# A change to a kernel

A Trainium2 kernel in raw Bass. Each change is traced through the code before it is run; then its result is given, and at the end why.

## The inputs

From the reference program:

~~~python
D_MODEL = 1024
BATCH = 1
SEQ = 512
DEPTH = 2
A_GROUPS = 8
A_GROUP_DIM = 64
A_WIDTH = A_GROUPS * A_GROUP_DIM
A_CHUNK = 128
B_HEADS = 8
B_HEAD_DIM = 64
B_WIDTH = B_HEADS * B_HEAD_DIM
B_BRANCHES = ((128, 1), (512, 4), (2048, 16))
B_BLOCK = 128
C_HEADS = 4
C_DK = 128
C_DV = 256
C_GATE_RANK = 16
C_TAU = 16.0
C_CHUNK = 64
D_FF = 2816
CONV_W = 3
EPS = 1e-6
NEG = -1e30
N_EVEN = (DEPTH + 1) // 2
N_ODD = DEPTH // 2
EVEN_IN = 2 * A_WIDTH + 3 * B_WIDTH
ODD_IN = 2 * C_HEADS * C_DK + 2 * C_HEADS * C_DV + C_GATE_RANK
N_HEADS_ATTN = 8
HEAD_DIM = 64
N_KV_GROUPS = 2
HEADS_PER_GROUP = N_HEADS_ATTN // N_KV_GROUPS
D_ATTN = N_HEADS_ATTN * HEAD_DIM
D_KV = N_KV_GROUPS * HEAD_DIM
D_CONV = D_MODEL - D_ATTN
CONV_WIDTH = 3
CMP_BLOCK = 32
CMP_STRIDE = 16
CMP_OVERLAP = CMP_BLOCK // CMP_STRIDE
CMP_HIDDEN = 256
SEL_BLOCK = 64
SEL_RATIO = SEL_BLOCK // CMP_STRIDE
N_SELECT = 16
WINDOW = 512
Q_BLOCK = 128
ROPE_THETA = 500000.0
ROPE_DIM = HEAD_DIM // 4
NEG_INF = -1e30
def setup_inputs(seed=0):
    out = dict(first_inputs(seed))
    for name, value in second_inputs(seed + 1).items():
        if name != "x":
            out[name + "_2"] = value
    return out
def setup_inputs(seed=0):
    import zlib
    import numpy as np
    out = dict(_drawn_inputs(seed))
    spreads = {}
    factors = {'ev_a_ln_b': 8.0,
     'ev_q_g': 5.195,
     'ev_k_g': 4.489,
     'ffn_conv_b': 4.357,
     'cmp_pe_k_2': 8.0,
     'cmp_pe_v_2': 2.941,
     'ffn2_norm_post_2': 2.714}
    for name, (base, spread) in spreads.items():
        noise = np.random.default_rng([zlib.crc32(name.encode()), seed]).standard_normal(out[name].shape)
        drawn = base * np.exp(spread * noise) if base else spread * noise
        out[name] = __import__('jax').numpy.asarray(drawn.astype(out[name].dtype))
    for name, factor in factors.items():
        out[name] = (out[name] * factor).astype(out[name].dtype)
    return out
~~~

## The kernel

This version passes the check below. Parts that the changes do not touch are left out, as marked.

~~~python
from contextlib import ExitStack
import numpy as np
import concourse.bass as bass
from concourse import mybir
F32 = mybir.dt.float32
F32R = mybir.dt.float32r
I32 = mybir.dt.int32
ALU = mybir.AluOpType
ACT = mybir.ActivationFunctionType
AX = mybir.AxisListType
P = 128
T = 512
# ... lines 13 to 15 left out
FT = FF // P
FPAIRS = FT // 2
EPS = 1e-6
NEG = -1e30
CW = 256
HD = 64
CHUNK = KT * CW
RING = 4
# ... lines 24 to 26 left out
TT = T // P
N_NORMS = 10
N_POST = 6
PC = {}
def _columns():
    at = 0
# ... lines 33 to 35 left out
        PC[name] = at
        at += n
    return at
PCOLS = _columns()
# ... lines 40 to 47 left out
class Count:
# ... lines 49 to 53 left out
    def __call__(self, sem, k=1):
# ... lines 55 to 57 left out
    def skip(self, sem, k=1):
        self.n[id(sem)] = self.n.get(id(sem), 0) + k
    def loop(self, eng, trips, body):
        before, marks = dict(self.n), (self.chunk, self.group)
# ... lines 62 to 83 left out
class Core:
    def __init__(self, nc, ctx):
        self.nc = nc
        def at(name, shape, offset, dt=F32, parts=P):
            t = nc.alloc_sbuf_tensor_at(name, [parts, *shape], dt, offset=offset)
            n = -(-int(np.prod(shape)) * 4 // 32) * 32
            return t, offset + n
# ... lines 91 to 96 left out
        MH = o
        self.hid_hi, o = at("hid_hi", [FT, T], MH, F32R)
        ML = o
# ... lines 100 to 102 left out
        self.w_lo, _ = at("w_lo", [RING, KT, CW], RAW, F32R)
        self.w_hi, o = at("w_hi", [RING, KT, CW], o, F32R)
        self.rstd, o = at("rstd", [T], o)
        self.acc, o = at("acc", [2, T], o)
        SC = o
        self.sq, o = at("sq", [2, T], SC)
        VA = o
        self.val, o = at("val", [2, T], VA)
        self.diag, _ = at("diag", [TT, P], o)
        self.gate, o = at("gate", [2, T + 2], o)
        self.par, o = at("par", [PCOLS], o)
        self.ident, o = at("ident", [P], o)
        self.ones, o = at("ones", [P], o)
        self.blockones, o = at("blockones", [P], o)
        self.stat, o = at("stat", [64], o)
        self.col, o = at("col", [8], o)
# ... lines 119 to 121 left out
        self.y, _ = at("y", [KT, T], HH)
        M1, M2 = MH + 8 * T * 4, ML + 8 * T * 4
        self.ev_qk, _ = at("ev_qk", [8, T], M1)
        self.ev_u, _ = at("ev_u", [4, T], M1 + 16384)
        self.ev_mask, _ = at("ev_mask", [T], M1 + 24576)
        self.tri, _ = at("tri", [P], M1 + 26624)
        self.ev_vx, _ = at("ev_vx", [TT, 512], M2)
        self.ev_bs, _ = at("ev_bs", [4, P], M2 + 8192)
        self.ev_vtok, _ = at("ev_vtok", [TT, 512], M2 + 16384)
        self.ev_ws, _ = at("ev_ws", [8, P], M2 + 24576)
        self.ev_mix, _ = at("ev_mix", [4, T], ML + 8192)
        self.ev_p = [at(f"ev_p{i}", [2, T], o)[0] for i, o in enumerate((M2, M2 + 4096, M2 + 10240))]
        self.ev_pT, _ = at("ev_pT", [2, 2, T], HL)
        self.od_q, _ = at("od_q", [4, T], M1)
        self.od_k, _ = at("od_k", [4, T], M1 + 8192)
        self.od_b, _ = at("od_b", [T], M1 + 16384)
        self.od_e1, _ = at("od_e1", [T], M1 + 18432)
        self.od_e2, _ = at("od_e2", [T], M1 + 20480)
        self.od_e3, _ = at("od_e3", [T], M1 + 22528)
        self.od_s0, _ = at("od_s0", [4, CW], M1 + 24576)
        self.od_vtok, _ = at("od_vtok", [TT, 1024], M2)
        self.od_at, _ = at("od_at", [TT, P], M2 + 18432)
        self.od_ga, _ = at("od_ga", [T], M2 + 20480)
        self.od_reset, _ = at("od_reset", [T], M2 + 22528)
        self.od_wa, _ = at("od_wa", [512], M2 + 24576)
        self.od_mask, _ = at("od_mask", [P], M2 + 26624, I32)
        self.od_decays, _ = at("od_decays", [4, 8], M2 + 27648)
        self.od_kstoks, _ = at("od_kstoks", [4, T], ML + 8192)
        self.od_s1, _ = at("od_s1", [3, CW], MH + 12288)
        self.od_t1, _ = at("od_t1", [T], ML)
        self.od_t2, _ = at("od_t2", [T], ML + 2048)
        self.od_r, _ = at("od_r", [8, T], MH)
        self.b_q, _ = at("b_q", [4, T], M1)
        self.b_qr, _ = at("b_qr", [4, T], M1 + 8192)
        self.b_flat, _ = at("b_flat", [1024], M1 + 12288)
# ... lines 157 to 162 stand in the diff
        self.b_k, _ = at("b_k", [2, T], M1 + 24576)
        self.b_cmask0, _ = at("b_cmask0", [TT, 4, 32], M1 + 24576)
        self.b_r, _ = at("b_r", [2, 2, T], M2)
        self.b_a_hi, _ = at("b_a_hi", [2, 16 * 64], M2 + 8192, F32R)
        self.b_a_lo, _ = at("b_a_lo", [2, 16 * 64], M2 + 16384, F32R)
        self.b_p, _ = at("b_p", [3, 2, T], M2)
        self.b_pT, _ = at("b_pT", [2, 2, T], M2 + 12288)
        self.b_oT, _ = at("b_oT", [4, T], M2 + 20480)
        self.b_w2k, _ = at("b_w2k", [2, P], M2 + 24576)
        self.b_w2v, _ = at("b_w2v", [2, HD], M2 + 25600)
        self.b_hT, _ = at("b_hT", [2, 2, 4, 32], M2 + 26112)
        self.b_kc, _ = at("b_kc", [32], M2 + 28160)
# ... lines 175 to 188 stand in the diff
        self.b_cmask, _ = at("b_cmask", [TT, 4, 32], ML + 13312, F32R)
        self.ps = [nc.alloc_psum_tensor(f"main{i}", [P, 2, T], F32) for i in range(2)]
        self.mp = [nc.alloc_psum_tensor(f"misc{i}", [P, 2, T], F32) for i in range(2)]
        self.m = [self.mp[i // 2][:, i % 2, :] for i in range(4)]
        self.score_slot = {}
        self.result_slot = {}
        def sem(name):
            return ctx.enter_context(nc.semaphore(name))
# ... lines 197 to 216 left out
        self.acc_ready = sem("acc_ready")
# ... lines 218 to 274 left out
        self.b_masks_loaded = sem("b_masks_loaded")
# ... lines 276 to 295 left out
        self.half_sq = sem("half_sq")
        self.half_ssq = sem("half_ssq")
# ... lines 298 to 301 left out
        self.masks_turned = sem("masks_turned")
        self.half_spread = sem("half_spread")
        self.half_diag = sem("half_diag")
        self.a_cmp_norm = sem("a_cmp_norm")
        self.a_oT = sem("a_oT")
        self.a_copied = sem("a_copied")
# ... lines 308 to 313 stand in the diff
        self.a_cmp_sub = sem("a_cmp_sub")
        self.a_cmp_exp = sem("a_cmp_exp")
        self.a_gate_exp = sem("a_gate_exp")
        self.a_val = sem("a_val")
        self.diag_ready = sem("diag_ready")
        self.spread_ready = sem("spread_ready")
        self.rstd_copied = sem("rstd_copied")
# ... lines 321 to 341 left out
def chunk_products(pe, n, c, acc, hi, lo, nk, k0=0, start=True, stop=True, wait_k=None, mt=2, at={}):
# ... lines 343 to 360 left out
def token_products(pe, n, c, acc, at={}):
# ... lines 362 to 393 left out
def token_sums(pe, bank, ones, src, start, stop):
    for i in range(TT):
        last = pe.matmul(bank[:, i:i + 1], src[:, i * P:(i + 1) * P], ones[:, 0:1],
                         start=start and i == 0, stop=stop and i == TT - 1)
    return last
def sum_squares(pe, n, c):
    n.skip(c.acc_ready, 5)
    pe.wait_ge(c.acc_ready, n(c.acc_ready))
    token_sums(pe, c.m[0], c.ones, c.acc[:, 0, :], True, True).then_inc(c.ssq_ready, 1)
def spread(pe, n, c):
    for i in range(TT):
        pe.wait_ge(c.diag_ready, n(c.diag_ready))
        last = pe.matmul(c.m[1][:, i * P:(i + 1) * P], c.ones[:, :], c.diag[:, i, :], start=True, stop=True)
    last.then_inc(c.spread_ready, 1)
def norm_hooks(pe, n, c):
    return {1: lambda: sum_squares(pe, n, c), 3: lambda: spread(pe, n, c)}
def first_pair(pe, n, c, accs):
    slots = [n.chunk % RING, (n.chunk + 1) % RING]
# ... lines 412 to 459 left out
    for _ in range(k):
# ... lines 461 to 464 left out
def last_sums(pe, n, c):
    pe.wait_ge(c.p_sqb, n(c.p_sqb, 4))
    token_sums(pe, c.m[0], c.ones, c.sq[:, 1, :], False, True).then_inc(c.ssq_ready, 1)
# ... lines 468 to 472 left out
    chunk_products(pe, n, c, slot_after_extra(pe, n, c), c.h_hi, c.h_lo, KT, at={1: lambda: spread(pe, n, c)})
    chunk_products(pe, n, c, slot_after_extra(pe, n, c), c.h_hi, c.h_lo, KT)
    def pair(e, i):
        for _ in range(2):
# ... lines 477 to 482 left out
        acc = group_slot(pe, n, c)
# ... lines 484 to 492 left out
def out_tensor(pe, n, c):
    def two_groups(e, i):
        for _ in range(2):
            chunk_products(e, n, c, group_slot(e, n, c), c.hid_hi, c.hid_lo, KT)
    chunk_products(pe, n, c, group_slot(pe, n, c), c.hid_hi, c.hid_lo, KT, wait_k=c.hid_lo_done)
# ... lines 498 to 500 left out
def split_next(act, n, c):
    s = n.chunk % RING
    act.wait_ge(c.w_loaded[s], n(c.w_loaded[s], 16))
    act.activation(c.w_hi[:, s, :, :].rearrange("p k n -> p (k n)"), c.stage[:, s, :], ACT.Copy)\
        .then_inc(c.w_hi_done, 1)
    n.chunk += 1
def norm_std(act, n, c):
    act.wait_ge(c.ssq_ready, n(c.ssq_ready))
    act.activation(c.col[:, 0:4], c.m[0][:, 0:4], ACT.Sqrt, bias=c.eps, scale=1.0 / D).then_inc(c.std_ready, 1)
def norm_copy(act, n, c):
    n.skip(c.acc_ready, 2)
    norm_std(act, n, c)
    act.wait_ge(c.spread_ready, n(c.spread_ready))
    act.activation(c.rstd[:, :], c.m[1][:, :], ACT.Copy).then_inc(c.rstd_copied, 1)
def next_h_scalar(act, n, c, m, ready, norm):
    if ready is not None:
        act.wait_ge(ready, n(ready))
    for j in range(2):
        col = PC["norm"] + norm * 8
        act.activation(tile(c.h_hi, 2 * m + j), tile(c.x, 2 * m + j), ACT.Copy,
                       scale=c.par[:, bass.ds(col + 2 * m + j, 1)]).then_inc(c.h_hi_done, 1)
    act.wait_ge(c.acc_ready, n(c.acc_ready))
    carry(act, c, True)
    act.activation(c.sq[:, :, :], two(c.x, m), ACT.Square).then_inc(c.sq_ready, 1)
def ffn_in_scalar(act, n, c, conv):
    def pair(e, i, last=False):
        e.wait_ge(c.gate_ready, n(c.gate_ready))
        if conv is not None:
            for j in range(2):
                f = 2 * i + j
                col = PC["fcw"] + conv * FT * 3
                e.activation(c.sq[:, j, :], c.gate[:, j, 0:T], ACT.Identity,
                             bias=c.par[:, bass.ds(PC["fcb"] + conv * FT + f, 1)],
                             scale=c.par[:, bass.ds(col + f, 1)]).then_inc(c.conv_tap, 1)
            e.wait_ge(c.conv_sum, n(c.conv_sum, 4))
            e.activation(c.sq[:, :, :], c.sq[:, :, :], ACT.Silu).then_inc(c.act_ready, 1)
        else:
            e.activation(c.sq[:, :, :], c.gate[:, :, 2:], ACT.Silu).then_inc(c.act_ready, 1)
# ... lines 539 to 542 left out
        e.activation(two(c.hid_hi, i), c.val[:, :, :], ACT.Copy).then_inc(c.hid_hi_done, 1)
# ... lines 544 to 550 left out
def result_scalar(act, n, c, chunks, norm, post):
# ... lines 552 to 557 left out
    for m in range(4):
        for _ in range(chunks):
            split_next(act, n, c)
        acc = c.ps[(c.result_slot[post] + m) % 2]
        if m < 3:
# ... lines 563 to 566 left out
            act.activation(out[:, 0, :], acc[:, 0, :], ACT.Square).then_inc(c.p_sqa, 1)
            act.wait_ge(c.p_yg, n(c.p_yg))
            act.activation(out[:, 1, :], acc[:, 1, :], ACT.Square).then_inc(c.p_sqb, 1)
        else:
            act.wait_ge(c.bank0_done, n(c.bank0_done))
            act.wait_ge(c.p_add, n(c.p_add))
            act.activation(c.sq[:, 0, :], acc[:, 0, :], ACT.Square).then_inc(c.p_sqa, 1)
            act.activation(c.col[:, 4:5], c.eps, ACT.Sqrt)
            act.wait_ge(c.chunk_done, n.chunk - AHEAD)
            act.activation(c.sq[:, 1, :], acc[:, 1, :], ACT.Square).then_inc(c.p_sqb, 1)
# ... lines 577 to 581 left out
    for k in range(KT):
        act.wait_ge(c.x_ready, n(c.x_ready))
        col = PC["norm"] + norm * 8 + k
        act.activation(c.h_hi[:, k, :], c.x[:, k, :], ACT.Copy, scale=c.par[:, col:col + 1])\
            .then_inc(c.h_hi_done, 1)
        if k == 1:
            act.activation(c.acc[:, :, :], two(c.x, 0), ACT.Square).then_inc(c.sq_ready, 1)
        if k in (3, 5):
            act.activation((c.sq, c.val)[k // 4][:, :, :], two(c.x, k // 2), ACT.Square).then_inc(c.sq_ready, 1)
        if k == 7:
            act.wait_ge(c.acc_ready, n(c.acc_ready, 2))
            act.activation(c.sq[:, :, :], two(c.x, 3), ACT.Square).then_inc(c.sq_ready, 1)
# ... lines 594 to 602 left out
def norm_recip(dve, n, c):
    norm_diag(dve, n, c)
    n.skip(c.spread_ready)
    dve.wait_ge(c.rstd_copied, n(c.rstd_copied))
# ... lines 607 to 624 left out
    col = PC["norm"] + norm * 8
# ... lines 626 to 631 left out
def ffn_in_vector(dve, n, c, conv):
    rstd = over_tiles(c.rstd[:, :])
# ... lines 634 to 683 left out
        col = PC["post"] + post * 8 + 2 * m + b
        return dve.tensor_scalar(c.y[:, 2 * m + b, :], acc[:, b, :], c.par[:, col:col + 1], None, ALU.mult)
    for m in range(4):
        acc = c.ps[n.slot()]
# ... lines 688 to 724 left out
        col = PC["norm"] + norm * 8 + k
# ... lines 726 to 751 left out
def even_tensor(pe, n, c, norm):
# ... lines 753 to 757 left out
    def zv(at={}):
# ... lines 759 to 782 left out
    def scores(s):
# ... lines 784 to 793 left out
        for hh in range(2):
            rows = slice(HD * hh, HD * hh + HD)
# ... lines 796 to 800 left out
        for hh in range(2):
# ... lines 802 to 826 left out
    z(at=norm_hooks(pe, n, c))
# ... lines 828 to 830 left out
    z(at={4: row_sums})
# ... lines 832 to 848 left out
def even_scalar(act, n, c, norm, a, out):
# ... lines 850 to 870 left out
    def centred_squares():
        act.wait_ge(c.xn_ready, 1)
        act.wait_ge(c.head_done, n(c.head_done))
        for t in range(TT):
            last = act.activation(c.sq[:, t % 2, :], c.ev_vx[:, t, :], ACT.Square, bias=c.stat[:, 40 + t:41 + t],
                                  accum_out=c.stat[:, 44 + t:45 + t])
# ... lines 877 to 887 left out
    def exps(s):
        m, i = EV_STEPS[s]
        for hh in range(2):
# ... lines 891 to 893 left out
            act.activation(p, p, ACT.Exp, bias=c.stat[:, u:u + 1], scale=-1.0,
                           accum_out=c.stat[:, 48 + u:49 + u]).then_inc(c.exp_ready, 1)
    def copies(s):
        m, i = EV_STEPS[s]
        for hh in range(2):
# ... lines 899 to 940 left out
def even_vector(dve, n, c, norm):
    rstd = over_tiles(c.rstd[:, :])
# ... lines 943 to 990 left out
        col = PC["lng"] + m
# ... lines 992 to 1007 left out
        for hh in range(2):
# ... lines 1009 to 1018 left out
        for hh in range(2):
# ... lines 1020 to 1072 left out
def odd_tensor(pe, n, c, norm):
# ... lines 1074 to 1108 left out
    def output(h):
        pe.wait_ge(c.attn_masked, h + 1)
        pe.wait_ge(c.state_ready, (N_CH - 1) * (h + 1))
        for k in range(2):
            bank = c.m[1 + k]
# ... lines 1114 to 1123 left out
    def sums(h):
# ... lines 1125 to 1127 left out
        last.then_inc(c.half_ssq, 1)
# ... lines 1129 to 1135 left out
    def zv(at={}):
# ... lines 1137 to 1139 left out
    z(at={**norm_hooks(pe, n, c), 7: lambda: logits(0)})
    z()
    z(at={4: lambda: turn(0), 5: lambda: logits(1)})
# ... lines 1143 to 1145 left out
    z(at={2: lambda: sums(0), 5: lambda: spread_head(0)})
    zv({0: lambda: turn(3), 2: lambda: attn(1), 5: lambda: late_kv(1), 7: lambda: output(1)})
    z(at={2: lambda: sums(1), 5: lambda: spread_head(1)})
    zv({2: lambda: attn(2), 5: lambda: late_kv(2), 7: lambda: output(2)})
    z(at={2: lambda: sums(2), 4: lambda: spread_head(2), 5: lambda: attn(3), 7: lambda: late_kv(3)})
    z(at={1: lambda: output(3), 4: lambda: sums(3), 6: lambda: spread_head(3)})
    out_tensor(pe, n, c)
def odd_scalar(act, n, c, norm, a, out):
# ... lines 1154 to 1156 left out
    def decay(h):
        bias = c.par[:, PC["ba"] + h:PC["ba"] + h + 1]
        act.wait_ge(c.logit_ready, n(c.logit_ready))
        act.activation(c.od_t1[:, :], c.m[3][:, :], ACT.Abs, bias=bias).then_inc(c.abs_ready, 1)
        act.wait_ge(c.abs_ready, n(c.abs_ready))
        act.activation(c.od_t1[:, :], c.od_t1[:, :], ACT.Exp, scale=-1.0).then_inc(c.abs_ready, 1)
        act.wait_ge(c.abs_ready, n(c.abs_ready))
        act.activation(c.od_t1[:, :], c.od_t1[:, :], ACT.Ln, bias=c.one).then_inc(c.ln_ready, 1)
    def exps(h):
        act.wait_ge(c.decay_ready, n(c.decay_ready))
        act.activation(c.od_e1[:, :], c.od_b[:, :], ACT.Exp, scale=1.0 / TAU).then_inc(c.od_exp, 1)
        act.wait_ge(c.left_ready, n(c.left_ready))
        act.activation(c.od_e3[:, :], c.od_e3[:, :], ACT.Exp, scale=1.0 / TAU).then_inc(c.od_exp, 1)
        act.activation(c.od_e2[:, :], c.od_b[:, :], ACT.Exp, scale=-1.0 / TAU).then_inc(c.od_exp, 1)
    def keys(h):
        act.wait_ge(c.ks_turned, n(c.ks_turned))
        act.activation(c.od_kstoks[:, h, :], c.m[3][:, :], ACT.Copy).then_inc(c.kstok_ready, 1)
    def squares(h):
        act.wait_ge(c.o_copied, n(c.o_copied))
        act.activation(c.sq[:, :, :], head_out(c, h)[:, :, :], ACT.Square).then_inc(c.head_sq, 1)
    def std(h):
        act.wait_ge(c.half_ssq, n(c.half_ssq))
# ... lines 1179 to 1189 left out
    def high(h):
        act.wait_ge(c.mixed, n(c.mixed))
        act.activation(c.hid_hi[:, 2 * h:2 * h + 2, :], head_out(c, h)[:, :, :], ACT.Copy).then_inc(c.hid_hi_done, 1)
# ... lines 1193 to 1242 left out
def odd_vector(dve, n, c, norm):
# ... lines 1244 to 1256 left out
    def decay(h):
        dve.wait_ge(c.ln_ready, n(c.ln_ready))
        dve.tensor_scalar(c.od_t2[:, :], c.m[3][:, :], c.par[:, PC["ba"] + h:PC["ba"] + h + 1], 0.0,
                          ALU.add, ALU.min).then_inc(c.od_chain, 1)
# ... lines 1261 to 1287 left out
    def states(h, js):
        dve.wait_ge(c.kv_ready, n(c.kv_ready))
        for j in js:
            if j == 0:
                dve.tensor_copy(state(c, 1), kv_cell(c, 0)).then_inc(c.state_ready, 1)
            else:
                dve.wait_ge(c.state_ready, n(c.state_ready))
                dve.scalar_tensor_tensor(state(c, j + 1), state(c, j), c.od_decays[:, h, j:j + 1],
                                         kv_cell(c, j), ALU.mult, ALU.add).then_inc(c.state_ready, 1)
# ... lines 1297 to 1393 left out
STEPS = nsa_steps()
N_STEPS = len(STEPS)
EXPS = [2 * len(brs) for _, _, brs in STEPS]
def exps_until(s):
    return sum(EXPS[:s])
def group_starts(s):
    return s == 0 or STEPS[s][0] != STEPS[s - 1][0]
def group_ends(s):
# ... lines 1402 to 1410 stand in the diff
    def compressed(kv):
        acc = group_slot(pe, n, c)
        pe.wait_ge(c.a_lo_done, n(c.a_lo_done))
        for half in range(2):
# ... lines 1415 to 1448 left out
        for t in range(TT):
            last = pe.transpose(c.m[3][:, t * P:(t + 1) * P], c.b_kv[:, 1, t * P:(t + 1) * P], c.ident[:, :])
        last.then_inc(c.tok_ready, 1)
# ... lines 1452 to 1458 stand in the diff
    def gates_turn():
        pe.wait_ge(c.gates_taken, n(c.gates_taken))
# ... lines 1461 to 1464 left out
    def scores(s):
        i, m, brs = STEPS[s]
        w = (i + 1) * P
        bank = c.ps[(s + c.score_slot[l]) % 2]
# ... lines 1469 to 1484 stand in the diff
        for hh in range(2):
            pe.wait_ge(c.a_norm, 2 * (N_STEPS * l + s) + hh + 1)
            pe.wait_ge(c.a_copied, 50 * l + 2 * s + hh + 1)
            for t in range(len(brs) * (i + 1)):
                last = pe.transpose(c.m[hh][:, t * P:(t + 1) * P], c.b_p[:, s % 3, hh, t * P:(t + 1) * P],
                                    c.ident[:, :])
            last.then_inc(c.a_probT, 1)
    def values(s):
        i, m, brs = STEPS[s]
        pe.wait_ge(c.a_copied, 50 * l + 2 * s + 4)
        for r, br in enumerate(brs):
            for j in range(i + 1):
                t = r * (i + 1) + j
                for hh in range(2):
                    last = pe.matmul(c.m[2 + i % 2][HD * hh:HD * hh + HD, m * P:(m + 1) * P],
                                     c.b_va[:, br, j, hh, :], c.b_pT[:, s % 2, hh, t * P:(t + 1) * P],
                                     start=False, stop=group_ends(s) and r == len(brs) - 1 and j == i)
        if group_ends(s):
# ... lines 1503 to 1509 stand in the diff
                    rows = slice(HD * hh, HD * hh + HD)
                    pe.matmul(c.mp[1][:, hh, i * P + m * 32:i * P + (m + 1) * 32],
                              c.b_q[rows, m, i * P:(i + 1) * P], c.b_kc[rows, :],
                              start=i == 0 and m == 0, stop=False)
        for hh in range(2):
# ... lines 1515 to 1517 left out
    def compressed_prob_turn():
        pe.wait_ge(c.a_cmp_norm, l + 1)
        for hh in range(2):
# ... lines 1521 to 1523 left out
            last.then_inc(c.a_probT, 1)
    def compressed_values(i):
# ... lines 1526 to 1529 left out
        if i < 2:
            pe.wait_ge(c.a_oT, 4 * l + 2 - i)
        for m in range(4):
            for hh in range(2):
# ... lines 1534 to 1543 stand in the diff
            last = pe.matmul(c.m[2][:, i * P:(i + 1) * P], c.ones[:, :], c.diag[:, i, :], start=True, stop=True)
        last.then_inc(c.half_spread, 1)
    first_pair(pe, n, c, [group_slot(pe, n, c), extra_slot(n, c)])
    chunk_products(pe, n, c, slot_after_extra(pe, n, c), c.h_hi, c.h_lo, KT, at={1: lambda: spread(pe, n, c)})
# ... lines 1548 to 1568 left out
    z()
    rope_was_read()
    gates_turn()
# ... lines 1572 to 1581 stand in the diff
    c.score_slot[l] = n.slot()
# ... lines 1583 to 1591 stand in the diff
        if s >= 3:
            if group_starts(s - 3):
                compressed_values(STEPS[s - 3][0])
            values(s - 3)
    def half(acc, s, k0, start, stop, at={}):
        for k in range(k0, k0 + 4):
            if k in at:
                at[k]()
            for m in range(2):
                w = (c.w_hi[:, s, k, m * P:(m + 1) * P], c.w_lo[:, s, k, m * P:(m + 1) * P])
                r = (c.hid_hi[:, k, :], c.hid_lo[:, k, :])
                for j, (a, b) in enumerate(((1, 0), (0, 1), (0, 0))):
                    last = pe.matmul(acc[:, m, :], w[a], r[b], start=start and k == k0 and j == 0,
# ... lines 1605 to 1614 stand in the diff
            last = pe.matmul(c.m[1][:, i * P:(i + 1) * P], c.ones[:, :], c.diag[:, i, :], start=True, stop=True)
        last.then_inc(c.half_spread, 1)
    c.result_slot[post] = n.slot()
    slots = [n.chunk % RING, (n.chunk + 1) % RING]
# ... lines 1619 to 1627 stand in the diff
        half(accs[j], slots[j], 0, False, True, at=tile_done if j == 0 else {}).then_inc(c.chunk_done, 1)
        n.chunk += 1
    chunk_products(pe, n, c, group_slot(pe, n, c), c.hid_hi, c.hid_lo, KT)
# ... lines 1631 to 1655 stand in the diff
        act.wait_ge(c.tok_ready, n(c.tok_ready))
        act.activation(c.b_va[:, b, :, :, :], c.m[3][:, :].rearrange("p (t g d) -> p t g d", t=TT, g=2),
                       ACT.Copy).then_inc(c.tok_copied, 1)
# ... lines 1659 to 1678 left out
    trig(c.b_cos)
    rounded(0)
    split_next(act, n, c)
# ... lines 1682 to 1694 stand in the diff
        last = act.activation(c.b_kc[r, 0:N_CMP], c.m[3][r, g * N_CMP:(g + 1) * N_CMP], ACT.Copy)
# ... lines 1696 to 1701 stand in the diff
    for m in range(4):
        r = slice(32 * m, 32 * m + 32)
        last = act.activation(c.b_vbd[r, :, m, :], c.m[3][r, 0:P].rearrange("p (g d) -> p g d", g=2), ACT.Copy)
    last.then_inc(c.cmp_copied, 1)
    token_values(1)
    split_next(act, n, c)
    act.wait_ge(c.gates_turned, n(c.gates_turned))
# ... lines 1709 to 1716 stand in the diff
        act.wait_ge(c.a_probT, 50 * l + hh + 1)
        act.activation(c.b_pcT[:, hh, :], c.m[hh][:, :], ACT.Copy).then_inc(c.a_copied, 1)
    split_next(act, n, c)
    groups = 0
    half_done = n(c.half_done, 2)
    for s in range(N_STEPS + 4):
        if s >= 4 and group_ends(s - 4):
            i = STEPS[s - 4][0]
# ... lines 1725 to 1734 stand in the diff
            w = (i + 1) * P * len(brs)
            for hh in range(2):
                act.wait_ge(c.a_probT, 50 * l + 2 * s - 2 + hh + 1)
                act.activation(c.b_pT[:, (s - 2) % 2, hh, 0:w], c.m[hh][:, 0:w], ACT.Copy).then_inc(c.a_copied, 1)
# ... lines 1739 to 1766 stand in the diff
    act.wait_ge(c.half_ssq, n(c.half_ssq))
    act.activation(c.col[:, 0:4], c.m[0][:, 0:4], ACT.Sqrt, bias=c.eps, scale=1.0 / 512).then_inc(c.half_std, 1)
    for m in range(4):
        act.wait_ge(c.a_val, 4 * l + m + 1)
        act.activation(c.hid_hi[:, m, :], c.b_oT[:, m, :], ACT.Copy).then_inc(c.hid_hi_done, 1)
    n.skip(c.group_taken, 14)
    result_scalar(act, n, c, 1, norm, post)
def nsa_vector(dve, n, c, l, norm, post):
    def take(dst, scale=1.0, extra=False):
# ... lines 1776 to 1783 left out
    def step(ins):
        ins.then_inc(c.nsa_step, 1)
        dve.wait_ge(c.nsa_step, n(c.nsa_step))
# ... lines 1787 to 1796 left out
    def rope_k(b):
# ... lines 1798 to 1800 left out
        dve.tensor_tensor(c.b_ang[:, :], c.m[1][:, :], c.b_sin[:, :], ALU.mult).then_inc(c.rope_read, 1)
        dve.wait_ge(c.rope_read, n(c.rope_read))
        step(dve.tensor_tensor(k, k, c.b_ang[:, :], ALU.add))
# ... lines 1804 to 1810 stand in the diff
        dve.wait_ge(c.rope_read, n(c.rope_read))
        dve.wait_ge(c.nsa_step, n(c.nsa_step))
        q = c.b_qr[:, 2 * j:2 * j + 2, :]
        step(dve.tensor_tensor(q, q, c.val[:, :, :], ALU.add))
# ... lines 1815 to 1842 left out
    def hidden(kv):
        n.skip(c.chunk_done)
        dve.wait_ge(c.chunk_done, n(c.chunk_done))
        dve.tensor_copy(c.b_h[kv][0:BOTH, :], c.ps[n.slot()][0:BOTH, 0, 0:CW]).then_inc(c.group_taken, 1)
# ... lines 1847 to 1901 left out
    step(dve.tensor_reduce(cst, cells, AX.X, ALU.max, negate=True))
# ... lines 1903 to 1907 left out
    rows = c.b_cst[:, :, :].rearrange("p h (i m) -> p h i m", i=TT)
# ... lines 1909 to 1916 left out
    def shares(s):
        i, m, brs = STEPS[s]
        w = (i + 1) * P
        dve.wait_ge(c.a_prob, 64 * l + exps_until(s + 1))
        den = c.b_den[:, s % 4, :].rearrange("p (h b) -> p h b", h=2)[:, :, brs[0]:brs[-1] + 1]
        gate = c.b_g[:, i, 8 + 4 * m:12 + 4 * m].rearrange("p (h b) -> p h b", h=2)[:, :, brs[0]:brs[-1] + 1]
        step(dve.reciprocal(den, den))
# ... lines 1924 to 1960 stand in the diff
                                     c.hid_hi[:, 4 + m, :].bitcast(F32), ALU.mult, ALU.subtract)\
                .then_inc(c.hid_lo_done, 1)
    dve.wait_ge(c.half_std, n(c.half_std))
    step(dve.reciprocal(c.col[:, 0:4], c.col[:, 0:4]))
    for i in range(TT):
        last = dve.tensor_scalar(c.diag[:, i, :], c.ident[:, :], c.col[:, i:i + 1], None, ALU.mult)
# ... lines 1967 to 1979 left out
def build(nc, a, out, plan, n_chunks):
    ctx = ExitStack()
    with ctx:
# ... lines 1983 to 1992 left out
        def _(sp):
            n = Count()
            sp.dma_start(c.par[:, :], a["par"]).then_inc(c.params_loaded, 16)
# ... lines 1996 to 2035 left out
        def _(act):
# ... lines 2037 to 2039 left out
            act.dma_start(c.ones[:, :], a["ones"]).then_inc(c.ones_loaded, 16)
# ... lines 2041 to 2054 left out
def first_scalar(act, n, c, norm, a, out):
    for p in range(PARTS):
        act.wait_ge(c.w_part[p], 16)
        act.activation(c.w_hi[:, 0, 2 * p:2 * p + 2, :].rearrange("p k n -> p (k n)"),
                       c.stage[:, 0, p * PART:(p + 1) * PART], ACT.Copy).then_inc(c.part_hi, 1)
# ... lines 2060 to 2067 left out
    for m, t in enumerate((c.acc, c.sq, c.val, c.sq)):
        if m == 3:
            act.wait_ge(c.acc_ready, n(c.acc_ready, 2))
        act.activation(t[:, :, :], two(c.x, m), ACT.Square).then_inc(c.sq_ready, 1)
# ... lines 2072 to 2074 left out
        col = PC["norm"] + norm * 8 + k
# ... lines 2076 to 2108 left out
        after = 4 + 3 * (l + 1) if l == 0 else None
# ... lines 2110 to 2113 left out
def weight_chunks(w):
    rows, cols = w.shape
# ... lines 2116 to 2153 left out
def parameters(a):
    par = np.zeros((P, PCOLS), np.float32)
# ... lines 2156 to 2179 left out
def constants():
    p = np.arange(P)
    q, k = p[:, None], p[None, :]
    dist = q - np.arange(T)[None, :] + 384
# ... lines 2184 to 2188 left out
    cmask = np.full((P, TT, 4, 32), NEG, np.float32)
# ... lines 2190 to 2196 left out
            turn[h + d, h + d + 8] = 1
    return dict(
        ident=np.eye(P, dtype=np.float32), ones=np.ones((P, P), np.float32),
# ... lines 2200 to 2206 stand in the diff
    from concourse import mybir as _mybir
    from concourse.bass_utils import run_bass_kernel_spmd as _run
    a = {k: np.asarray(v) for k, v in inputs.items()}
# ... lines 2210 to 2229 left out
~~~

## The check

Each version is built for the chip and then run in the instruction-level simulator with its race detector on. The run must end, and the outputs must be finite and agree with the reference within bounds. A version can fail by a data race, a semaphore race, a deadlock, NaN or inf, wrong values, a read of memory that it has not written, or a refusal by the build. The simulator fills memory that was never written with NaN and refuses most reads of bytes that still belong to an earlier tile.

## Change 1, to the kernel above

~~~diff
--- before.py
+++ after.py
@@ -157,6 +157,7 @@
         self.b_u = [at("b_u0", [2, T], M1 + 20480)[0], at("b_u1", [2, T], ML + 8192)[0]]
         self.b_vbd, _ = at("b_vbd", [2, 4, HD], M1 + 16384)
         self.b_pcT, _ = at("b_pcT", [2, T], M1 + 18432)
+        self.b_amask, _ = at("b_amask", [T], MH + 4160)
         self.b_den, _ = at("b_den", [4, 4], M1 + 24064)
         self.b_nmax, _ = at("b_nmax", [4, 4], M1 + 24128)
         self.b_cst, _ = at("b_cst", [2, 16], M1 + 24192)
@@ -175,14 +176,12 @@
         self.b_va, _ = at("b_va", [2, TT, 2, HD], MH)
         self.b_cos, _ = at("b_cos", [T], MH + 4160)
         self.b_g, _ = at("b_g", [TT, 24], MH + 6208)
-        self.b_mask, _ = at("b_mask", [P], MH + 6592, F32R)
         self.b_identr, _ = at("b_identr", [P], MH + 7104, F32R)
         self.b_valid, _ = at("b_valid", [1], MH + 7616)
         self.b_sin, _ = at("b_sin", [T], MH + 8192)
         self.b_ang, _ = at("b_ang", [T], MH + 10240)
         self.b_pos, _ = at("b_pos", [T], MH + 12288, I32)
         self.b_turn, _ = at("b_turn", [P], MH + 14336)
-        self.b_mask0, _ = at("b_mask0", [P], MH + 14848)
         self.b_y, _ = at("b_y", [4, T], ML)
         self.b_kv, _ = at("b_kv", [2, T], ML + 8192)
         self.b_h = [at("b_h0", [CW], ML + 12288)[0], at("b_h1", [CW], ML + 15360)[0]]
@@ -308,6 +307,7 @@
         self.a_norm = sem("a_norm")
         self.a_score = sem("a_score")
         self.a_max = sem("a_max")
+        self.a_sum = sem("a_sum")
         self.a_prob = sem("a_prob")
         self.a_probT = sem("a_probT")
         self.a_pv = sem("a_pv")
@@ -1402,9 +1402,11 @@
     return s == N_STEPS - 1 or STEPS[s][0] != STEPS[s + 1][0]
 def score_view(c, l, s):
     i, _, brs = STEPS[s]
+    return c.ps[(s + c.score_slot[l]) % 2]
+def step_prob(c, s, hh, r):
+    i, _, brs = STEPS[s]
     w = (i + 1) * P
-    t = c.ps[(s + c.score_slot[l]) % 2][:, :, 0:w * len(brs)]
-    return t if len(brs) == 1 else t.rearrange("p b (r k) -> p b r k", r=2)
+    return c.b_p[:, s % 3, hh, r * w:(r + 1) * w]
 def nsa_tensor(pe, n, c, l, norm, post):
     def z(**kw):
         chunk_products(pe, n, c, group_slot(pe, n, c), c.h_hi, c.h_lo, KT, **kw)
@@ -1452,7 +1454,7 @@
     def turn_q(j):
         pe.wait_ge(c.q_taken, n(c.q_taken))
         for k in range(2):
-            last = pe.matmul(c.m[1 + k][:, :], c.b_turn[:, :], c.b_q[:, 2 * j + k, :], start=True, stop=True)
+            last = pe.matmul(c.m[1 - j + k][:, :], c.b_turn[:, :], c.b_q[:, 2 * j + k, :], start=True, stop=True)
         last.then_inc(c.rope_ps, 1)
     def rope_was_read():
         pe.wait_ge(c.rope_read, n(c.rope_read))
@@ -1469,16 +1471,12 @@
         if s < 2:
             pe.wait_ge(c.group_taken, n.group - 1 + s)
         else:
-            pe.wait_ge(c.a_prob, 64 * l + exps_until(s - 1))
+            pe.wait_ge(c.a_max, 64 * l + exps_until(s - 1))
         for r, br in enumerate(brs):
             for hh in range(2):
                 rows = slice(HD * hh, HD * hh + HD)
-                pe.matmul(bank[:, hh, r * w:(r + 1) * w], c.b_qr[rows, m, i * P:(i + 1) * P],
-                          c.b_k[rows, br, 0:w], start=r == 0, stop=False)
-        for hh in range(2):
-            for r in range(len(brs)):
-                last = pe.matmul(bank[:, hh, r * w + i * P:r * w + (i + 1) * P], c.b_identr[:, :],
-                                 c.b_mask[:, :], start=False, stop=r == len(brs) - 1)
+                last = pe.matmul(bank[:, hh, r * w:(r + 1) * w], c.b_qr[rows, m, i * P:(i + 1) * P],
+                                 c.b_k[rows, br, 0:w], start=True, stop=True)
         last.then_inc(c.a_score, 1)
     def turn(s):
         i, m, brs = STEPS[s]
@@ -1503,7 +1501,7 @@
             last.then_inc(c.a_pv, 1)
     def compressed_scores():
         pe.wait_ge(c.cmp_copied, 2 * l + 1)
-        pe.wait_ge(c.masks_turned, 3 * (l + 1))
+        pe.wait_ge(c.masks_turned, 2 * (l + 1))
         for i in range(TT):
             for m in range(4):
                 for hh in range(2):
@@ -1534,10 +1532,8 @@
                 pe.matmul(c.m[2 + i % 2][HD * hh:HD * hh + HD, m * P:(m + 1) * P], c.b_vbd[:, hh, m, :],
                           c.b_pcT[:, hh, i * P:(i + 1) * P], start=m == 0, stop=False)
     def half_sums():
-        pe.wait_ge(c.half_sq, n(c.half_sq, 2))
-        for k in range(4):
-            last = token_sums(pe, c.m[2], c.ones, (c.sq, c.val)[k // 2][:, k % 2, :], k == 0, k == 3)
-        last.then_inc(c.half_ssq, 1)
+        pe.wait_ge(c.a_sum, 5 * l + 1)
+        token_sums(pe, c.m[2], c.ones, c.acc[:, 0, :], True, True).then_inc(c.half_ssq, 1)
     def half_spread():
         pe.wait_ge(c.half_diag, n(c.half_diag))
         for i in range(TT):
@@ -1572,10 +1568,10 @@
     z()
     pe.wait_ge(c.a_gate_exp, l + 1)
     turn_q(1)
-    rope_was_read()
     pe.wait_ge(c.tok_copied, n(c.tok_copied))
     compressed_scores()
     z()
+    rope_was_read()
     compressed_prob_turn()
     z()
     z()
@@ -1583,9 +1579,9 @@
     for s in range(N_STEPS + 3):
         if s < N_STEPS:
             scores(s)
-        if s == 3:
+        if s == 5:
             half_sums()
-        if s == 6:
+        if s == 8:
             half_spread()
         if 2 <= s < N_STEPS + 2:
             turn(s - 2)
@@ -1605,10 +1601,8 @@
                                      stop=stop and k == k0 + 3 and j == 2)
         return last
     def o_sums():
-        pe.wait_ge(c.a_oT, 4 * l + 4)
-        for k in range(4):
-            last = token_sums(pe, c.m[0], c.ones, (c.sq, c.val)[k // 2][:, k % 2, :], k == 0, k == 3)
-        last.then_inc(c.half_ssq, 1)
+        pe.wait_ge(c.a_sum, 5 * l + 5)
+        token_sums(pe, c.m[0], c.ones, c.acc[:, 1, :], True, True).then_inc(c.half_ssq, 1)
     def o_spread():
         pe.wait_ge(c.half_diag, n(c.half_diag))
         for i in range(TT):
@@ -1619,9 +1613,9 @@
     accs = [group_slot(pe, n, c), group_slot(pe, n, c)]
     pe.wait_ge(c.w_lo_done, n(c.w_lo_done))
     pe.wait_ge(c.hid_lo_done, n(c.hid_lo_done, 4))
-    half(accs[0], slots[0], 4, True, False, at={6: o_sums})
+    half(accs[0], slots[0], 4, True, False, at={7: o_sums})
     pe.wait_ge(c.w_lo_done, n(c.w_lo_done))
-    half(accs[1], slots[1], 4, True, False, at={5: o_spread})
+    half(accs[1], slots[1], 4, True, False, at={6: o_spread})
     first = n(c.hid_lo_done, 4) - 4
     tile_done = {k: (lambda k=k: pe.wait_ge(c.hid_lo_done, first + k + 1)) for k in range(4)}
     for j in range(2):
@@ -1631,25 +1625,27 @@
     chunk_halves(pe, n, c, group_slot(pe, n, c), c.hid_hi, c.hid_lo, KT, 0, True, lambda: first_sums(pe, n, c))
     last_sums(pe, n, c)
 def nsa_scalar(act, n, c, l, norm, post, a, out):
+    split_next(act, n, c)
+    n.skip(c.acc_ready, 2)
+    norm_std(act, n, c)
     act.wait_ge(c.nsa_free, n(c.nsa_free))
     act.dma_start(c.b_pos[:, :], a["pos"]).then_inc(c.pos_loaded, 16)
     act.dma_start(c.b_turn[:, :], a["b_turn"]).then_inc(c.turn_loaded, 16)
-    act.dma_start(c.b_mask0[:, :], a["b_mask"]).then_inc(c.b_masks_loaded, 16)
+    act.wait_ge(c.spread_ready, n(c.spread_ready))
+    act.activation(c.rstd[:, :], c.m[1][:, :], ACT.Copy).then_inc(c.rstd_copied, 1)
+    split_next(act, n, c)
     act.dma_start(c.b_cmask0[:, :, :, :], a["b_cmask"]).then_inc(c.b_masks_loaded, 16)
     act.dma_start(c.b_valid[:, :], a["b_valid"]).then_inc(c.b_masks_loaded, 16)
     act.dma_start(c.b_w2k[:, :, :], a["w2k"][l]).then_inc(c.w2_loaded, 16)
     act.dma_start(c.b_w2v[:, :, :], a["w2v"][l]).then_inc(c.w2_loaded, 16)
-    split_next(act, n, c)
-    split_next(act, n, c)
-    norm_copy(act, n, c)
     act.wait_ge(c.kc_taken, n(c.kc_taken))
     for par in range(2):
         for g in range(2):
             act.dma_start(c.b_r[64 * par:64 * par + 64, :, g, 0:T - par],
                           c.sq[64 * g:64 * g + 64, :, par:T]).then_inc(c.pairs_loaded, 16)
-    act.wait_ge(c.b_masks_loaded, n(c.b_masks_loaded, 48))
+    act.wait_ge(c.b_masks_loaded, n(c.b_masks_loaded, 32))
+    n.skip(c.b_masks_loaded, 16)
     act.activation(c.b_identr[:, :], c.ident[:, :], ACT.Copy).then_inc(c.masks_turned, 1)
-    act.activation(c.b_mask[:, :], c.b_mask0[:, :], ACT.Copy).then_inc(c.masks_turned, 1)
     act.activation(c.b_cmask[:, :, :, :], c.b_cmask0[:, :, :, :], ACT.Copy)\
         .then_inc(c.masks_turned, 1)
     def token_values(b):
@@ -1682,13 +1678,13 @@
     rounded(1)
     token_values(0)
     split_next(act, n, c)
+    split_next(act, n, c)
+    split_next(act, n, c)
     gelu(0)
-    split_next(act, n, c)
     trig(c.b_sin)
     split_next(act, n, c)
     act.wait_ge(c.zeros_ready, l + 1)
     turned_h()
-    split_next(act, n, c)
     act.wait_ge(c.cmp_out, n(c.cmp_out))
     for g in range(2):
         r = slice(HD * g, HD * g + HD)
@@ -1696,6 +1692,7 @@
     last.then_inc(c.cmp_copied, 1)
     gelu(1)
     split_next(act, n, c)
+    split_next(act, n, c)
     turned_h()
     split_next(act, n, c)
     act.wait_ge(c.cmp_out, n(c.cmp_out))
@@ -1709,8 +1706,8 @@
     act.activation(c.b_g[:, :, :].rearrange("p t h -> p (t h)"), c.m[1][:, 0:TT * 24], ACT.Exp, scale=-1.0)\
         .then_inc(c.a_gate_exp, 1)
     split_next(act, n, c)
-    split_next(act, n, c)
     act.wait_ge(c.a_cmp_sub, l + 1)
+    act.dma_start(c.b_amask[:, :], a["b_amask"]).then_inc(c.b_masks_loaded, 16)
     act.activation(c.b_p[:, 2, :, :], c.b_p[:, 2, :, :], ACT.Exp).then_inc(c.a_cmp_exp, 1)
     split_next(act, n, c)
     for hh in range(2):
@@ -1725,10 +1722,9 @@
             bank = c.m[2 + i % 2][:, :].rearrange("p (m q) -> p m q", m=4)
             act.wait_ge(c.a_pv, 4 * l + groups + 1)
             act.activation(c.b_oT[:, :, i * P:(i + 1) * P], bank, ACT.Copy)
-            for j in range(2):
-                last = act.activation((c.sq, c.val)[j][:, :, i * P:(i + 1) * P], bank[:, 2 * j:2 * j + 2, :],
-                                      ACT.Square)
-            last.then_inc(c.a_oT, 1)
+            if groups >= 1:
+                act.wait_ge(c.a_sum, 5 * l + 1 + groups)
+            act.activation(c.sq[:, 0, :].rearrange("p (m q) -> p m q", m=4), bank, ACT.Square).then_inc(c.a_oT, 1)
             groups += 1
         if 2 <= s < N_STEPS + 2:
             i, m, brs = STEPS[s - 2]
@@ -1739,28 +1735,27 @@
         if s < N_STEPS:
             i, m, brs = STEPS[s]
             w = (i + 1) * P
-            act.wait_ge(c.a_max, N_STEPS * l + s + 1)
             for hh in range(2):
                 for r, br in enumerate(brs):
-                    u = hh * len(brs) + r
-                    act.activation(c.b_p[:, s % 3, hh, r * w:(r + 1) * w],
-                                   c.ps[(s + c.score_slot[l]) % 2][:, hh, r * w:(r + 1) * w],
-                                   ACT.Exp, bias=c.b_nmax[:, s % 4, u:u + 1],
-                                   accum_out=c.b_den[:, s % 4, 2 * hh + br:2 * hh + br + 1]).then_inc(c.a_prob, 1)
+                    u = 2 * hh + br
+                    act.wait_ge(c.a_max, 64 * l + exps_until(s) + hh * len(brs) + r + 1)
+                    act.activation(step_prob(c, s, hh, r), step_prob(c, s, hh, r), ACT.Exp, scale=-1.0,
+                                   bias=c.b_nmax[:, s % 4, u:u + 1],
+                                   accum_out=c.b_den[:, s % 4, u:u + 1]).then_inc(c.a_prob, 1)
         if s == 2:
             act.wait_ge(c.conv_done, n(c.conv_done))
             for j in range(2):
                 act.activation((c.sq, c.val)[j][:, :, :], c.b_y[:, 2 * j:2 * j + 2, :], ACT.Square)\
                     .then_inc(c.half_sq, 1)
-        if s == 4:
+        if s == 6:
             act.wait_ge(c.half_ssq, n(c.half_ssq))
             act.activation(c.col[:, 0:4], c.m[2][:, 0:4], ACT.Sqrt, bias=c.eps, scale=1.0 / 512)\
                 .then_inc(c.half_std, 1)
-        if 9 <= s < 13:
-            if s == 9:
+        if 11 <= s < 15:
+            if s == 11:
                 act.wait_ge(c.half_done, half_done)
-            col = PC["con"] + 4 * l + s - 9
-            act.activation(c.hid_hi[:, s - 5, :], c.b_y[:, s - 9, :], ACT.Copy, scale=c.par[:, col:col + 1])\
+            col = PC["con"] + 4 * l + s - 11
+            act.activation(c.hid_hi[:, s - 7, :], c.b_y[:, s - 11, :], ACT.Copy, scale=c.par[:, col:col + 1])\
                 .then_inc(c.hid_hi_done, 1)
         if s == N_STEPS:
             act.activation(c.col[:, 4:5], c.eps, ACT.Sqrt)
@@ -1804,7 +1799,7 @@
     def rope_q(j):
         dve.wait_ge(c.rope_ps, n(c.rope_ps))
         for k in range(2):
-            last = dve.tensor_tensor(c.b_qr[:, 2 * j + k, :], c.m[1 + k][:, :], c.b_sin[:, :], ALU.mult)
+            last = dve.tensor_tensor(c.b_qr[:, 2 * j + k, :], c.m[1 - j + k][:, :], c.b_sin[:, :], ALU.mult)
         last.then_inc(c.rope_read, 1)
         dve.tensor_tensor(c.val[:, :, :], c.b_q[:, 2 * j:2 * j + 2, :], over_tiles(c.b_cos[:, :]), ALU.mult)\
             .then_inc(c.nsa_step, 1)
@@ -1924,37 +1919,56 @@
         step(dve.tensor_tensor(den, den, gate, ALU.mult))
         for hh in range(2):
             for r, br in enumerate(brs):
-                p = c.b_p[:, s % 3, hh, r * w:(r + 1) * w]
+                p = step_prob(c, s, hh, r)
                 u = 2 * hh + br
                 last = dve.tensor_scalar(p, p, c.b_den[:, s % 4, u:u + 1], None, ALU.mult)
             last.then_inc(c.a_norm, 1)
-    for s in range(N_STEPS + 1):
+    def group_sums(s):
+        g = 3 - STEPS[s][0]
+        i = STEPS[s][0]
+        dve.wait_ge(c.a_oT, 4 * l + g + 1)
+        dve.tensor_reduce(c.acc[:, 1, i * P:(i + 1) * P], c.sq[:, 0, :].rearrange("p (m q) -> p q m", m=4), AX.X,
+                          ALU.add).then_inc(c.a_sum, 1)
+    for s in range(N_STEPS + 5):
         if s < N_STEPS:
-            k = len(STEPS[s][2])
-            out = c.b_nmax[:, s % 4, 0:2 * k]
+            i, _, brs = STEPS[s]
+            w = (i + 1) * P
             dve.wait_ge(c.a_score, 25 * l + s + 2)
-            dve.tensor_reduce(out if k == 1 else out.rearrange("p (b r) -> p b r", b=2), score_view(c, l, s),
-                              AX.X, ALU.max, negate=True).then_inc(c.a_max, 1)
+            if s == 0:
+                dve.wait_ge(c.b_masks_loaded, 48 * (l + 1))
+            if s >= 2:
+                dve.wait_ge(c.a_probT, 50 * l + 2 * s - 2)
+            for hh in range(2):
+                for r, br in enumerate(brs):
+                    dve.tensor_tensor_reduce(step_prob(c, s, hh, r), score_view(c, l, s)[:, hh, r * w:(r + 1) * w],
+                                             c.b_amask[:, T - w:T], -1.0, 3e38, ALU.add, ALU.min,
+                                             c.b_nmax[:, s % 4, 2 * hh + br:2 * hh + br + 1]).then_inc(c.a_max, 1)
         if s == 0:
             gated(1)
             signal(c.conv_done)
-        if s >= 1:
+        if 1 <= s <= N_STEPS:
             shares(s - 1)
-        if s == 5:
+        if s == 4:
+            dve.wait_ge(c.half_sq, n(c.half_sq, 2))
+            step(dve.tensor_tensor(c.sq[:, :, :], c.sq[:, :, :], c.val[:, :, :], ALU.add))
+            dve.tensor_tensor(c.acc[:, 0, :], c.sq[:, 0, :], c.sq[:, 1, :], ALU.add).then_inc(c.a_sum, 1)
+        if s >= 5 and s - 5 < N_STEPS and group_ends(s - 5):
+            group_sums(s - 5)
+        if s == 7:
             dve.wait_ge(c.half_std, n(c.half_std))
             step(dve.reciprocal(c.col[:, 0:4], c.col[:, 0:4]))
             for i in range(TT):
                 last = dve.tensor_scalar(c.diag[:, i, :], c.ident[:, :], c.col[:, i:i + 1], None, ALU.mult)
             last.then_inc(c.half_diag, 1)
-        if 7 <= s < 9:
-            if s == 7:
+        if 9 <= s < 11:
+            if s == 9:
                 dve.wait_ge(c.half_spread, n(c.half_spread))
-            x = c.b_y[:, 2 * s - 14:2 * s - 12, :]
+            x = c.b_y[:, 2 * s - 18:2 * s - 16, :]
             dve.tensor_tensor(x, x, over_tiles(c.m[2][:, :]), ALU.mult).then_inc(c.half_done, 1)
-        if s == 9:
+        if s == 11:
             dve.wait_ge(c.half_done, n(c.half_done, 2))
-        if 10 <= s < 14:
-            m = s - 10
+        if 12 <= s < 16:
+            m = s - 12
             col = PC["con"] + 4 * l + m
             dve.wait_ge(c.hid_hi_done, n(c.hid_hi_done))
             dve.scalar_tensor_tensor(c.hid_lo[:, 4 + m, :], c.b_y[:, m, :], c.par[:, col:col + 1],
@@ -2200,7 +2214,7 @@
         blockones=(q // HD == k // HD).astype(np.float32), tri=(q <= k).astype(np.float32),
         ev_mask=ev_mask.astype(np.float32), od_reset=reset,
         od_mask=((q // C_CHUNK == k // C_CHUNK) & (q <= k)).astype(np.int32),
-        b_mask=np.where(q >= k, 0, NEG).astype(np.float32), b_cmask=cmask,
+        b_amask=np.where(dist >= 0, 0, NEG).astype(np.float32), b_cmask=cmask,
         b_valid=(q >= 31).astype(np.float32), b_turn=turn)
 def kernel(**inputs):
     import concourse.bacc as _bacc
~~~

### Trace

1. The hunks in order.
- Layout: `b_amask` [T] at MH+4160 is added; `b_mask` and `b_mask0` go.
- Semaphore `a_sum` is added.
- `score_view` returns the whole pair of banks; `step_prob` names a `b_p` piece.
- `turn_q` and `rope_q` use `c.m[1 - j + k]`.
- `scores` waits on `a_max`, drops the mask matmuls and closes each matmul alone.
- `masks_turned` is awaited at 2 per layer.
- `half_sums` and `o_sums` read `c.acc` after `a_sum`.
- `rope_was_read` moves past one `z()`. The half hooks move to s=5 and s=8, the o hooks to k=7 and k=6.
- `nsa_scalar`: norm work, DMAs and splits are reordered; the `b_amask` DMA is added; group squares shrink to `sq[:, 0]`; Exp runs in place on `b_p`.
- `nsa_vector`: mask add and max use `tensor_tensor_reduce`; group sums are added and the half steps shift by two.
- Constants: `b_amask` replaces `b_mask`.

2. Does `b_amask` overwrite something live? It takes MH+4160 to MH+6208, exactly `b_cos`; `b_va` ends at MH+4096 and `b_g` starts at MH+6208. `b_cos` is last read in `rope_q(1)`, whose product is awaited through `nsa_step` before the next add. The DMA follows `act.wait_ge(c.a_cmp_sub, l + 1)`. The placement of `rope_q(1)` before that increment is in left-out lines. The PE issues `turn_q(1)` before `compressed_scores()`, consistent with that order. The later `hid_hi` tiles 2 and 3 are written after `a_val`, past the score loop.

3. Are mask counts exact? In layer 0 two DMAs give 32, awaited; the third gives 48, and Vector waits for `48 * (l + 1)` = 48. In layer 1 ACT's count is 48 after the skip, waits for 80, and Vector waits for 96. No other DMA is in flight on it at the last wait, so the full increment means landed data.

4. Mask values: for i=2, w=384, columns 128 to 511 give dist = q-(k+128)+384 = q+256-k, the causal distance. For i=0, columns 384 onward give q-k. Both are right.

5. Operand legality and sign: one input is PSUM, the other SBUF, so the limit of one PSUM tensor input that the Trainium skill states on its PSUM page holds. Output is -(score+mask), its minimum is minus the maximum, and Exp with scale -1 and that bias gives exp(score+mask-max). This takes scale to apply after the add; the defining text is not printed. Masked entries are +1e30, below 3e38, and become zero.

6. Slots of `b_p`. Sums: groups i=3 and 2 have 8 steps of one branch, i=1 and 0 have 4 steps of two, so 24 steps and 64 exps. At s=2 Vector waits `a_probT` 2, the compressed turn that read slot 2. At s=3 it waits 4, turn(0), which freed slot 0. At s=23 it waits 44, turn(20). Turn(s-3) is issued by the PE at s-1, after scores(s-1), so no cycle forms. ACT then awaits `a_max` piece by piece, in the Vector order hh, r.

7. Score banks: scores(2) waits `exps_until(1)` = 2, both reductions of step 0; Vector is now the bank's only reader. Two branches in one bank both use start=True. That clears bits, not data, and the first product needs no more accumulation, so both stand.

8. `b_nmax` and `b_den`, slot s%4: by Vector step s, shares(s-2) has already awaited Exp through s-2. Slot s-4 is free.

9. Half path. ACT squares at s=2; Vector adds at s=4 and raises `a_sum` to 5l+1; PE s=5 sums; ACT s=6 takes the root; Vector s=7 makes diag; PE s=8 spreads; Vector s=9 and 10 multiply; ACT s=11 to 14 writes tiles 4 to 7; Vector s=12 to 15 writes the low parts. Each wait points to an earlier or equal step whose own needs are met, and all indices match.

10. Does bank `c.m[2]` collide? Group i=2 starts at step 8, so the PE calls `compressed_values(2)` at s=11 and writes `c.m[2]`. Its printed predecessor is turn(9), waiting on shares(9), which Vector issues at s=10 before the second multiply that reads `c.m[2]`. The printed waits therefore leave that multiply uncovered, where the older steps 7 and 8 lay safely before shares(9). Four lines of `compressed_values` before `if i < 2:` are left out and are the place for a `half_done` wait. No fault can be declared from the printed text.

11. Group sums: ACT at s=11, 19, 23, 27 writes `sq[:, 0]`; Vector reduces at s=12, 20, 24, 28, and range(29) reaches 28. ACT's second group awaits 5l+2, the fourth 5l+4; five increments per layer. The first group's write follows the s=4 reads through `half_ssq`. `o_sums` waits 5l+5, after all four slices of `acc[:, 1]` are written. That also implies the fourth `a_oT`, which sits behind ACT's copies from `c.m[0]`.

12. Rope banks: j=1 now uses m[0] and m[1]. ACT's gate Exp read of m[1] is awaited by `a_gate_exp`; ACT reads issued earlier on that in-order queue precede it. Compressed scores write m[2] and m[3]; m[2] was read by rope_q(0), covered by the earlier `rope_was_read()`, and m[3] by `tok_copied`. The second `rope_was_read()` still precedes `compressed_prob_turn`, which rewrites m[0] and m[1].

13. ACT reorder: splits removed and added balance at zero. The second split now follows `spread_ready`. A hang needs PE or Vector to require that second split before `spread`; the bodies of `first_pair` and the start of `nsa_vector` are left out. ACT may be running ahead of PE (`n.chunk - AHEAD`), which makes such a need less likely. The three splits before `gelu(0)` carry the same kind of doubt. `b_cmask0` shares bytes with `b_k`, again ordered in unseen Vector lines.

14. Weighing: no printed line yields a certain fault. The riskiest new access is the mask read over the old `b_cos` bytes, closed by `a_cmp_sub` before the DMA and by the wait of `48 * (l + 1)` before the read. Residual risks are a race on `c.m[2]` at PE s=11 and a hang from the moved split. The forecast is a pass, with moderate confidence.

Verdict before the run: it passes the check (chance of passing: 64 in 100).

### Result

The version passed the check. It also gave the right result on a Trainium2 chip.

## Why change 1 passed

A near version failed with a data race:

~~~text
RaceCondition: Single-core race (core 0)
WRITE(b_pcT_108) without proper synchronization with prior op WRITE(b_amask_109) that updates b_masks_loaded to 48, but this WRITE only waited on b_masks_loaded >= 32. The prior op is SDMA packets on HWDGE queue of Activation (qActDynamicHW) engines 0,1,2,3,4,5,6,7,8,9,10,11,12,13,14,15 (#20 on engine 0).
Prior Instruction I-13779 : ACT DMACopy out=[dt.float32@b_amask_109_set:[[512, 128], [1, 512]]] in=[dt.float32@in_b_amask_set:[[512, 128], [1, 512]]] queue=qActDynamicHW mode=Copy oob_is_err=True cce_op=AluOpType.bypass single_packet=False ant_dge_precooked=True  update:S[b_masks_loaded]+=16
[cut]
~~~

From that version to this one:

~~~diff
--- before.py
+++ after.py
@@ -158,5 +158,5 @@
         self.b_vbd, _ = at("b_vbd", [2, 4, HD], M1 + 16384)
         self.b_pcT, _ = at("b_pcT", [2, T], M1 + 18432)
-        self.b_amask, _ = at("b_amask", [T], M1 + 20480)
+        self.b_amask, _ = at("b_amask", [T], MH + 4160)
         self.b_den, _ = at("b_den", [4, 4], M1 + 24064)
         self.b_nmax, _ = at("b_nmax", [4, 4], M1 + 24128)
@@ -1680,7 +1680,6 @@
     split_next(act, n, c)
     split_next(act, n, c)
+    split_next(act, n, c)
     gelu(0)
-    act.dma_start(c.b_amask[:, :], a["b_amask"]).then_inc(c.b_masks_loaded, 16)
-    split_next(act, n, c)
     trig(c.b_sin)
     split_next(act, n, c)
@@ -1694,5 +1693,7 @@
     gelu(1)
     split_next(act, n, c)
+    split_next(act, n, c)
     turned_h()
+    split_next(act, n, c)
     act.wait_ge(c.cmp_out, n(c.cmp_out))
     for m in range(4):
@@ -1700,5 +1701,4 @@
         last = act.activation(c.b_vbd[r, :, m, :], c.m[3][r, 0:P].rearrange("p (g d) -> p g d", g=2), ACT.Copy)
     last.then_inc(c.cmp_copied, 1)
-    split_next(act, n, c)
     token_values(1)
     split_next(act, n, c)
@@ -1708,4 +1708,5 @@
     split_next(act, n, c)
     act.wait_ge(c.a_cmp_sub, l + 1)
+    act.dma_start(c.b_amask[:, :], a["b_amask"]).then_inc(c.b_masks_loaded, 16)
     act.activation(c.b_p[:, 2, :, :], c.b_p[:, 2, :, :], ACT.Exp).then_inc(c.a_cmp_exp, 1)
     split_next(act, n, c)
~~~

The riskiest choice is where the new mask lives and when its DMA starts. `at("b_amask", [T], MH + 4160)` fills 2048 bytes, exactly those of `b_cos`. `b_va` ends at MH+4096 and `b_g` begins at MH+6208. The DMA is issued after `act.wait_ge(c.a_cmp_sub, l + 1)`, when the `b_cos` reads should be over; the Vector line that raises `a_cmp_sub` is left out, so that order is likely, not shown. Vector waits for `48 * (l + 1)` before its first read, and the later `hid_hi` writes over those bytes follow `a_val`.

The near version put the mask at M1+20480 to M1+22528. `b_pcT` starts at M1+18432 and is 4096 bytes long, so its whole second plane lies on the mask. The DMA was issued after `gelu(0)`, and the message says the `b_pcT` write had waited only for `b_masks_loaded >= 32`, while that DMA brings it to 48. Nothing ordered the two writes, and even if ordered, the later write of `b_pcT` would have destroyed the mask (not run). Moving the address removes the overlap, and moving the DMA makes the new address safe.

The rule is in the message, and the DMA page agrees: only the full semaphore count shows that data has landed.

The trace in hindsight. Steps 2 and 3 decided it: exact reuse of the `b_cos` bytes, a DMA after `a_cmp_sub`, and a Vector wait for 48, then 96. 

Recounted and holding: 24 steps with 64 exps; `a_probT` waits of 2, 4 and 44; group sums at 12, 20, 24 and 28; five `a_sum` increments; five splits added and five removed.

Steps 2, 10 and 13 rested on left-out lines, step 5 on undocumented operand order, and step 6 on group sizes that the counts 25, 50 and 64 support. The pass settles the step 10 doubt about `c.m[2]` and the step 13 doubts about the moved splits and `b_cmask0` for this version in the simulator, without showing which lines close them.

To carry over. When a DMA-loaded constant is placed over existing SBUF bytes, list every tile that covers those bytes from DMA issue to last read. Then check that earlier readers are awaited before the issue, that the consumer awaits the full count, and that no other tile is written there in between.
